# Second-layer expert sums kept in PSUM on top of the residual, final norm read from PSUM, and split weight loads for the last expert

A Trainium2 kernel in raw Bass, reviewed for correctness before it was run.

## The reference

~~~python
import jax, jax.numpy as jnp
from jax import lax
import numpy as np
D_MODEL = 1024
BATCH = 1
SEQ = 256
DEPTH = 2
CHUNK = 64
MIX_WIDTH = D_MODEL
A_HEADS = 4
A_DK = 128
A_DV = 128
B_HEADS = 4
B_DK = 64
B_DV = 128
GLA_RANK = 16
GLA_TAU = 16.0
C_HEADS = 4
C_DK = 64
C_DV = 128
ROPE_BASE = 10000.0
D_WIDTH = 512
D_BLOCKS = 8
D_BLOCK_DIM = D_WIDTH // D_BLOCKS
D_CONV = 4
RGLRU_C = 8.0
MOE_GROUPS = 4
MOE_EXPERTS_PER_GROUP = 8
MOE_N_EXPERTS = MOE_GROUPS * MOE_EXPERTS_PER_GROUP
MOE_TOPK = 2
MOE_DFF = 512
N_EVEN = (DEPTH + 1) // 2
N_ODD = DEPTH // 2
EPS = 1e-6
EVEN_SPLITS = (A_HEADS * A_DK, A_HEADS * A_DK, A_HEADS * A_DV, A_HEADS * A_DV,
               B_HEADS * B_DK, B_HEADS * B_DK, B_HEADS * B_DV, GLA_RANK, B_HEADS * B_DV)
EVEN_IN = sum(EVEN_SPLITS)
ODD_SPLITS = (C_HEADS * C_DK, C_HEADS * C_DK, C_HEADS * C_DV, C_HEADS * C_DV, D_WIDTH, D_WIDTH)
ODD_IN = sum(ODD_SPLITS)
kernel_name = 'hybrid_hgrn2_gla_retnet_rglru_hmoe'
def rms_norm(x, w):
    xf = x.astype(jnp.float32)
    y = xf * lax.rsqrt(jnp.mean(xf * xf, axis=-1, keepdims=True) + EPS)
    return (y * w.astype(jnp.float32)).astype(x.dtype)
def split_cols(t, sizes):
    return jnp.split(t, [int(c) for c in np.cumsum(sizes)[:-1]], axis=-1)
def split_heads(t, n_heads):
    B, L, _ = t.shape
    return t.reshape(B, L, n_heads, -1).transpose(0, 2, 1, 3)
def merge_heads(t):
    B, H, L, d = t.shape
    return t.transpose(0, 2, 1, 3).reshape(B, L, H * d)
def head_norm(o, w, center):
    if center:
        o = o - jnp.mean(o, axis=-1, keepdims=True)
    o = o * lax.rsqrt(jnp.mean(o * o, axis=-1, keepdims=True) + EPS)
    H, dv = o.shape[1], o.shape[3]
    return o * w.astype(jnp.float32).reshape(1, H, 1, dv)
def rope(t, pos):
    half = t.shape[-1] // 2
    inv = ROPE_BASE ** (-jnp.arange(half, dtype=jnp.float32) / half)
    ang = pos[:, None] * inv[None, :]
    cos, sin = jnp.cos(ang), jnp.sin(ang)
    t1, t2 = t[..., :half], t[..., half:]
    return jnp.concatenate([t1 * cos - t2 * sin, t1 * sin + t2 * cos], axis=-1)
def chunked_gla(q, k, v, log_g):
    B, H, L, dk = q.shape
    dv = v.shape[-1]
    n = L // CHUNK
    def to_chunks(t):
        return jnp.moveaxis(t.astype(jnp.float32).reshape(B, H, n, CHUNK, t.shape[-1]), 2, 0)
    causal = jnp.tril(jnp.ones((CHUNK, CHUNK), dtype=bool))[:, :, None]
    def step(S, blk):
        qc, kc, vc, gc = blk
        b = jnp.cumsum(gc, axis=2)
        b_last = b[:, :, -1:, :]
        o_inter = jnp.einsum('bhtd,bhdv->bhtv', qc * jnp.exp(b), S)
        rel = jnp.where(causal, b[:, :, :, None, :] - b[:, :, None, :, :], -jnp.inf)
        scores = jnp.einsum('bhtd,bhsd,bhtsd->bhts', qc, kc, jnp.exp(rel))
        o_intra = jnp.einsum('bhts,bhsv->bhtv', scores, vc)
        S = jnp.exp(b_last)[:, :, 0, :, None] * S + jnp.einsum(
            'bhsd,bhsv->bhdv', kc * jnp.exp(b_last - b), vc)
        return S, o_inter + o_intra
    S0 = jnp.zeros((B, H, dk, dv), jnp.float32)
    _, o = lax.scan(step, S0, (to_chunks(q), to_chunks(k), to_chunks(v), to_chunks(log_g)))
    return jnp.moveaxis(o, 0, 2).reshape(B, H, L, dv)
def even_mixer(h, w_in, lb, gla_w_up, gla_b_up, hgrn_norm_w, gla_norm_w, w_out):
    proj = (h @ w_in).astype(jnp.float32)
    a_q, a_f, a_i, a_g, b_q, b_k, b_v, b_low, b_r = split_cols(proj, EVEN_SPLITS)
    f = lb + (1.0 - lb) * jax.nn.sigmoid(a_f)
    o_a = chunked_gla(split_heads(a_q, A_HEADS), split_heads(1.0 - f, A_HEADS),
                      split_heads(a_i, A_HEADS), split_heads(jnp.log(f), A_HEADS))
    y_a = merge_heads(head_norm(o_a, hgrn_norm_w, False)) * jax.nn.silu(a_g)
    z = b_low @ gla_w_up + gla_b_up
    log_alpha = jax.nn.log_sigmoid(z) / GLA_TAU
    o_b = chunked_gla(split_heads(b_q * B_DK ** -0.5, B_HEADS), split_heads(b_k, B_HEADS),
                      split_heads(b_v, B_HEADS), split_heads(log_alpha, B_HEADS))
    y_b = merge_heads(head_norm(o_b, gla_norm_w, False)) * jax.nn.silu(b_r)
    y = jnp.concatenate([y_a, y_b], axis=-1).astype(h.dtype)
    return y @ w_out
def odd_mixer(h, w_in, ret_norm_w, conv_w, conv_b, w_r, b_r, w_i, b_i, lam, w_out):
    B, L, _ = h.shape
    proj = (h @ w_in).astype(jnp.float32)
    c_q, c_k, c_v, c_g, d_x, d_gate = split_cols(proj, ODD_SPLITS)
    pos = jnp.arange(L, dtype=jnp.float32)
    q = rope(split_heads(c_q, C_HEADS), pos)
    k = rope(split_heads(c_k, C_HEADS), pos) * C_DK ** -0.5
    log_gamma = jnp.log1p(-jnp.exp2(-5.0 - jnp.arange(C_HEADS, dtype=jnp.float32)))
    log_g = jnp.broadcast_to(log_gamma[None, :, None, None], (B, C_HEADS, L, C_DK))
    o_c = chunked_gla(q, k, split_heads(c_v, C_HEADS), log_g)
    y_c = merge_heads(head_norm(o_c, ret_norm_w, True)) * jax.nn.silu(c_g)
    xp = jnp.pad(d_x, ((0, 0), (D_CONV - 1, 0), (0, 0)))
    xc = conv_b
    for j in range(D_CONV):
        xc = xc + xp[:, j:j + L, :] * conv_w[j]
    xb = xc.reshape(B, L, D_BLOCKS, D_BLOCK_DIM)
    r = jax.nn.sigmoid(jnp.einsum('blnd,nde->blne', xb, w_r).reshape(B, L, D_WIDTH) + b_r)
    i = jax.nn.sigmoid(jnp.einsum('blnd,nde->blne', xb, w_i).reshape(B, L, D_WIDTH) + b_i)
    log_a = -RGLRU_C * r * jax.nn.softplus(-lam)
    a = jnp.exp(log_a)
    u = jnp.sqrt(-jnp.expm1(2.0 * log_a)) * (i * xc)
    def combine(left, right):
        a1, b1 = left
        a2, b2 = right
        return a1 * a2, a2 * b1 + b2
    _, hs = lax.associative_scan(combine, (a, u), axis=1)
    y_d = hs * jax.nn.gelu(d_gate)
    y = jnp.concatenate([y_c, y_d], axis=-1).astype(h.dtype)
    return y @ w_out
def hier_moe(h, w_group, b_group, w_expert, b_expert, w1, w3, w2):
    B, L, D = h.shape
    xt = h.reshape(B * L, D)
    g_logits = (xt @ w_group).astype(jnp.float32) + b_group
    g_prob = jax.nn.softmax(g_logits, axis=-1)
    g_idx = jnp.argmax(g_logits, axis=-1)
    g_w = jnp.take_along_axis(g_prob, g_idx[:, None], axis=-1)
    e_logits = ((xt @ w_expert).astype(jnp.float32) + b_expert).reshape(-1, MOE_GROUPS, MOE_EXPERTS_PER_GROUP)
    e_sel = jnp.take_along_axis(e_logits, g_idx[:, None, None], axis=1)[:, 0]
    top_v, top_i = lax.top_k(e_sel, MOE_TOPK)
    top_w = jax.nn.softmax(top_v, axis=-1)
    e_gate = jnp.sum(jax.nn.one_hot(top_i, MOE_EXPERTS_PER_GROUP) * top_w[..., None], axis=1)
    gate = (jax.nn.one_hot(g_idx, MOE_GROUPS)[:, :, None] * e_gate[:, None, :]
            * g_w[:, :, None]).reshape(-1, MOE_N_EXPERTS)
    def expert_step(acc, p):
        w1e, w3e, w2e, ge = p
        hid = jax.nn.silu(xt @ w1e) * (xt @ w3e)
        return acc + ge[:, None].astype(xt.dtype) * (hid @ w2e), None
    out, _ = lax.scan(expert_step, jnp.zeros_like(xt), (w1, w3, w2, gate.T))
    return out.reshape(B, L, D)
def setup_inputs(seed: int = 0) -> dict:
    key = jax.random.key(seed)
    ks = jax.random.split(key, 32)
    f32 = jnp.float32
    def nrm(k, shape, scale):
        return jax.random.normal(k, shape, f32) * scale
    def gain(k, shape):
        return 1.0 + 0.02 * jax.random.normal(k, shape, f32)
    u = jax.random.uniform(ks[18], (N_ODD, D_WIDTH), f32, minval=0.9, maxval=0.999)
    s = u ** (1.0 / RGLRU_C)
    return {
        'x': nrm(ks[0], (BATCH, SEQ, D_MODEL), 1.0),
        'norm_mix': gain(ks[1], (DEPTH, D_MODEL)),
        'norm_ffn': gain(ks[2], (DEPTH, D_MODEL)),
        'norm_final': gain(ks[3], (D_MODEL,)),
        'even_w_in': nrm(ks[4], (N_EVEN, D_MODEL, EVEN_IN), D_MODEL ** -0.5),
        'hgrn_lb_logits': nrm(ks[5], (DEPTH + 1, A_HEADS * A_DK), 0.5),
        'hgrn_norm_w': gain(ks[6], (N_EVEN, A_HEADS * A_DV)),
        'gla_w_up': nrm(ks[7], (N_EVEN, GLA_RANK, B_HEADS * B_DK), GLA_RANK ** -0.5),
        'gla_b_up': nrm(ks[8], (N_EVEN, B_HEADS * B_DK), 0.02),
        'gla_norm_w': gain(ks[9], (N_EVEN, B_HEADS * B_DV)),
        'even_w_out': nrm(ks[10], (N_EVEN, MIX_WIDTH, D_MODEL), MIX_WIDTH ** -0.5),
        'odd_w_in': nrm(ks[11], (N_ODD, D_MODEL, ODD_IN), D_MODEL ** -0.5),
        'ret_norm_w': gain(ks[12], (N_ODD, C_HEADS * C_DV)),
        'conv_w': nrm(ks[13], (N_ODD, D_CONV, D_WIDTH), D_CONV ** -0.5),
        'conv_b': nrm(ks[14], (N_ODD, D_WIDTH), 0.02),
        'rglru_w_r': nrm(ks[15], (N_ODD, D_BLOCKS, D_BLOCK_DIM, D_BLOCK_DIM), D_BLOCK_DIM ** -0.5),
        'rglru_b_r': nrm(ks[16], (N_ODD, D_WIDTH), 0.02),
        'rglru_w_i': nrm(ks[17], (N_ODD, D_BLOCKS, D_BLOCK_DIM, D_BLOCK_DIM), D_BLOCK_DIM ** -0.5),
        'rglru_b_i': nrm(ks[19], (N_ODD, D_WIDTH), 0.02),
        'rglru_lambda': jnp.log(s) - jnp.log1p(-s),
        'odd_w_out': nrm(ks[20], (N_ODD, MIX_WIDTH, D_MODEL), MIX_WIDTH ** -0.5),
        'moe_w_group': nrm(ks[21], (DEPTH, D_MODEL, MOE_GROUPS), D_MODEL ** -0.5),
        'moe_b_group': nrm(ks[22], (DEPTH, MOE_GROUPS), 0.01),
        'moe_w_expert': nrm(ks[23], (DEPTH, D_MODEL, MOE_N_EXPERTS), D_MODEL ** -0.5),
        'moe_b_expert': nrm(ks[24], (DEPTH, MOE_N_EXPERTS), 0.01),
        'moe_w1': nrm(ks[25], (DEPTH, MOE_N_EXPERTS, D_MODEL, MOE_DFF), D_MODEL ** -0.5),
        'moe_w3': nrm(ks[26], (DEPTH, MOE_N_EXPERTS, D_MODEL, MOE_DFF), D_MODEL ** -0.5),
        'moe_w2': nrm(ks[27], (DEPTH, MOE_N_EXPERTS, MOE_DFF, D_MODEL), MOE_DFF ** -0.5),
    }
def reference(x, norm_mix, norm_ffn, norm_final, even_w_in, hgrn_lb_logits, hgrn_norm_w,
              gla_w_up, gla_b_up, gla_norm_w, even_w_out, odd_w_in, ret_norm_w, conv_w, conv_b,
              rglru_w_r, rglru_b_r, rglru_w_i, rglru_b_i, rglru_lambda, odd_w_out,
              moe_w_group, moe_b_group, moe_w_expert, moe_b_expert, moe_w1, moe_w3, moe_w2):
    lb_table = jnp.cumsum(jax.nn.softmax(hgrn_lb_logits.astype(jnp.float32), axis=0), axis=0)
    for l in range(DEPTH):
        j = l // 2
        hn = rms_norm(x, norm_mix[l])
        if l % 2 == 0:
            mix = even_mixer(hn, even_w_in[j], lb_table[l], gla_w_up[j], gla_b_up[j],
                             hgrn_norm_w[j], gla_norm_w[j], even_w_out[j])
        else:
            mix = odd_mixer(hn, odd_w_in[j], ret_norm_w[j], conv_w[j], conv_b[j],
                            rglru_w_r[j], rglru_b_r[j], rglru_w_i[j], rglru_b_i[j],
                            rglru_lambda[j], odd_w_out[j])
        x = x + mix
        x = x + hier_moe(rms_norm(x, norm_ffn[l]), moe_w_group[l], moe_b_group[l],
                         moe_w_expert[l], moe_b_expert[l], moe_w1[l], moe_w3[l], moe_w2[l])
    return rms_norm(x, norm_final)
_drawn_inputs = setup_inputs
def setup_inputs(seed=0):
    import zlib
    import numpy as np
    out = dict(_drawn_inputs(seed))
    spreads = {}
    factors = {'norm_final': 9.001,
     'gla_b_up': 7.286,
     'ret_norm_w': 4.059,
     'rglru_b_r': 53.472,
     'rglru_b_i': 35.578,
     'moe_b_group': 2.748}
    for name, (base, spread) in spreads.items():
        noise = np.random.default_rng([zlib.crc32(name.encode()), seed]).standard_normal(out[name].shape)
        drawn = base * np.exp(spread * noise) if base else spread * noise
        out[name] = __import__('jax').numpy.asarray(drawn.astype(out[name].dtype))
    for name, factor in factors.items():
        out[name] = (out[name] * factor).astype(out[name].dtype)
    return out
~~~

## The kernel before

This version passed the check below.

Parts that the change does not touch are left out, as marked.

~~~python
from contextlib import ExitStack
import numpy as np
import concourse.bass as bass
from concourse import mybir
F32 = mybir.dt.float32
F32R = mybir.dt.float32r
I32 = mybir.dt.int32
U8 = mybir.dt.uint8
BF16 = mybir.dt.bfloat16
ACT = mybir.ActivationFunctionType
ALU = mybir.AluOpType
AX = mybir.AxisListType
P = 128
T = 256
TT = T // P
D = 1024
KC = D // P
EPS = 1e-6
HEADS = 4
CONV = 4
RG_C = 8.0
NG, NE_G = 4, 8
NE = NG * NE_G
ROUTE = NG + NE
FF = 512
PASS = 32
Q = P // PASS
SLOTS = 3
SLOT = 3 * D * FF // P
PIECE = KC * 512
ORDER = (2, 0, 1)
HALF = PIECE // 2
LOW_AT = 7680
LEVELS = (64, 32, 16, 8, 4, 2, 1)
GROUPS = ((0, 0), (1, 0), (0, 1), (1, 1))
OUT_BANKS = ((0, 2, 4, 5), (4, 6, 5, 7))
TURN_BANKS = ((1, 3, 6, 7), (0, 1, 2, 3))
PROJECT_AT = (0, 1, 2, 3, 4, 5, 7)
UNITS = ((1, 0), (1, PIECE), (1, 2 * PIECE), (0, 0))
STEPS = tuple([(n, u, h) for n, u in order for h in range(1 if n == "b_low" else 2)] for order in (
# ... lines 41 to 43 left out
POOL_STEPS = (range(9, 16), ())
SPLIT = ("a_f", "even_out1", "odd_out0")
# ... lines 46 to 48 left out
EVEN_COLS = {"a_q": 0, "a_f": 512, "a_i": 1024, "a_g": 1536, "b_qk": 2048, "b_v": 2560, "b_low": 3072, "b_r": 3088}
ODD_COLS = {"c_qk": 0, "c_v": 512, "c_g": 1024, "d_x": 1536, "d_gate": 2048}
SHAPE_CONSTS = {"ident": 128, "before": 128, "ones": 128, "swap": 128, "rope": 1024, "decay": 1536,
                "iota": 256, "down32": 32, "down4": 4}
VECTORS = {"norm_mix": 16, "norm_ffn": 16, "norm_route": 16, "lb": 12, "even_w": 8, "gla_b": 2, "ret_w": 4, "conv_w": 16,
# ... lines 54 to 87 left out
        self.sem, self.each = sem, each
    def at(self, stage, value):
        return self.sem, self.each * stage + value
def trunk(nc, x_in, even_w_in, even_w_out, odd_w_in, odd_w_out, gla_w_up, rglru_w_r, rglru_w_i,
          moe_w1, moe_w3, moe_w2, norm_final, vectors, shape_consts, masks_in, out):
    const_at, n_const = places(SHAPE_CONSTS)
    vec_at, n_vec = places(VECTORS)
    with ExitStack() as ctx:
        def sb(name, shape, dt=F32):
            return ctx.enter_context(nc.sbuf_tensor(name, shape, dt))
        def sem(name):
            return ctx.enter_context(nc.semaphore(name))
        bank = [ctx.enter_context(nc.psum_tensor(f"bank{i}", [P, 512], F32)) for i in range(8)]
        weights_at = -(-nc.sbuf_base // 32) * 32
        weights = sb("weights", [P, SLOTS, SLOT])
        act_at = -(-nc.sbuf_base // 32) * 32
        act_T = sb("act_T", [P, KC, T])
        y_at = -(-nc.sbuf_base // 32) * 32
        y_T = sb("y_T", [P, KC, T])
        consts = sb("consts", [P, n_const])
        vecs = sb("vecs", [P, n_vec])
        masks = sb("masks", [P, len(LEVELS) * P], U8)
        x = sb("x", [P, TT, D])
        tok = sb("tok", [P, TT, D])
        gates = sb("gates", [P, TT, D])
# ... lines 113 to 124 left out
        spare = sb("spare", [P, 4])
        def const(name, a=0, b=None):
            at, w = const_at[name]
            return consts[:, at + a:at + (w if b is None else b)]
# ... lines 129 to 147 left out
        SA = work(7680, 1536)
        SB = work(9216, 1536)
# ... lines 150 to 162 left out
        SC = work(3072, 1536)
        DXW = T + 4
# ... lines 165 to 263 left out
        got_scaled = sem("got_scaled")
        spread_turned = sem("spread_turned")
        spread_kept = sem("spread_kept")
        up_done = sem("up_done")
        silu_done = sem("silu_done")
        hid_ready = sem("hid_ready")
        hid_turned = sem("hid_turned")
        down_done = sem("down_done")
        y_kept = sem("y_kept")
        scattered = sem("scattered")
        weighed, final_scale, final_set, final_set_v = map(sem, ("weighed", "final_scale", "final_set", "final_set_v"))
        out_stored = sem("out_stored")
        def loads_before(slot, l):
            return l * len([e for e in range(NE) if ORDER[e % 3] == slot])
        def by_group(heads, grp):
            return heads[:, :].rearrange("p (a g h) -> p a g h", a=TT, g=2)[:, :, grp, :]
        pass_count = {}
        def over_experts(eng, l, expert, counts_ready):
            if l == 0:
                pass_count[eng.engine] = eng.alloc_register(f"passes_{eng.engine.name}")
                eng.reg_mov(pass_count[eng.engine], 0)
            n = pass_count[eng.engine]
            counts_ready()
            def one(e, slot, loads):
                tokens = eng.value_load(counts[0:1, bass.ds(e, 1)], min_val=0, max_val=T)
                def passes(body):
# ... lines 290 to 301 left out
        def _(sp_q):
            for a in range(TT):
                sp_q.dma_start(x[:, a, :], x_in[0, a * P:(a + 1) * P, :]).then_inc(x_loaded[a], 16)
            def piece(name, unit, w_in, cols, width=512):
# ... lines 306 to 308 left out
                if name in SPLIT:
                    for half in range(2):
                        part = slice(half * KC // 2, (half + 1) * KC // 2)
                        sp_q.dma_start(dst[:, part, :], src[:, part, :]).then_inc(half_loaded[name, half], 16)
                else:
                    sp_q.dma_start(dst, src).then_inc(piece_loaded[name], 16)
            def out_half(name, unit, w_out, first, half):
                slot, at = UNITS[unit]
                dst = weights[:, slot, at + half * HALF:at + (half + 1) * HALF].rearrange("p (k c) -> p k c", k=2)
                first += 2 * half
                src = w_out[0, first * P:(first + 2) * P, :].rearrange("(k p) c -> p k c", p=P)
                sp_q.dma_start(dst, src).then_inc(half_loaded[name, half], 16)
            def out_weights(name, unit, w_out, first):
                slot, at = UNITS[unit]
                dst = weights[:, slot, at:at + PIECE].rearrange("p (k c) -> p k c", k=4)
                src = w_out[0, first * P:(first + 4) * P, :].rearrange("(k p) c -> p k c", p=P)
                sp_q.dma_start(dst, src).then_inc(piece_loaded[name], 16)
            passes = sp_q.alloc_register("passes_SP")
            sp_q.reg_mov(passes, 0)
            def up_to(e):
                tokens = sp_q.value_load(counts[0:1, bass.ds(e, 1)], min_val=0, max_val=T)
                with sp_q.Fori(0, tokens, PASS):
                    sp_q.reg_add(passes, passes, 1)
                return sp_q.snap(passes, min_val=1, max_val=2 * NE * T // PASS)
            def up_of(slot, w):
                return weights[:, slot, w * PIECE:(w + 1) * PIECE]
            def load_up(l, e, slot):
                for w, src in enumerate((moe_w1, moe_w3)):
                    sp_q.dma_start(up_of(slot, w), src[l, bass.ds(e, 1)].rearrange("o (p k) f -> p (o k f)", k=KC)
                                   ).then_inc(up_loaded[slot], 16)
            def load_down(l, e, slot):
                sp_q.dma_start(weights[:, slot, 2 * PIECE:], moe_w2[l, bass.ds(e, 1)].rearrange("o (p c) d -> p (o c d)", c=Q)
                               ).then_inc(down_loaded[slot], 16)
            def early_up(l):
                sp_q.dma_start(up_of(ORDER[2], 1), moe_w3[l, 2].rearrange("(p k) f -> p (k f)", k=KC)
                               ).then_inc(up_loaded[ORDER[2]], 16)
            def first_experts(l):
                load_up(l, 0, ORDER[0])
                load_down(l, 0, ORDER[0])
                sp_q.wait_ge(*step_done.at(l, last_step(l, ("even_out0", "odd_out1")[l])))
                sp_q.dma_start(up_of(ORDER[2], 0), moe_w1[l, 2].rearrange("(p k) f -> p (k f)", k=KC)
                               ).then_inc(up_loaded[ORDER[2]], 16)
                sp_q.wait_ge(*mix_ready.at(l, 4))
                load_up(l, 1, ORDER[1])
                load_down(l, 1, ORDER[1])
            def take_over(l, e, slot, before):
                sp_q.wait_ge(up_done, before)
                load_up(l, e, slot)
                sp_q.wait_ge(down_done, before)
                load_down(l, e, slot)
            def load_experts(l):
                sp_q.wait_ge(*routed.at(l, 2))
                with sp_q.Fori(1, NE // 3) as i:
                    for s in range(3):
                        take_over(l, 3 * i + s, ORDER[s], up_to(3 * i + (s - 3)))
                for e in range(NE // 3 * 3, NE):
                    take_over(l, e, ORDER[e % 3], up_to(e - 3))
            C = EVEN_COLS
            sp_q.dma_start(consts[:, 0:P], shape_consts[:, 0:P]).then_inc(ident_loaded, 16)
            sp_q.dma_start(vecs[:, :], vectors).then_inc(vecs_loaded, 16)
            piece("a_f", 0, even_w_in, C["a_f"])
            piece("a_q", 1, even_w_in, C["a_q"])
            piece("b_low", None, even_w_in, C["b_low"], P)
            sp_q.dma_start(w_up, gla_w_up[0]).then_inc(w_up_loaded, 16)
            piece("b_qk", 2, even_w_in, C["b_qk"])
            sp_q.dma_start(masks_wide, masks_in).then_inc(masks_loaded, 16)
            piece("a_i", 3, even_w_in, C["a_i"])
            sp_q.dma_start(consts[:, P:], shape_consts[:, P:]).then_inc(consts_loaded, 16)
            sp_q.wait_ge(*step_done.at(0, last_step(0, "a_f")))
            piece("b_v", 0, even_w_in, C["b_v"])
# ... lines 379 to 388 left out
            for half in range(2):
                sp_q.wait_ge(*step_done.at(0, last_step(0, "b_r") - 1 + half))
                out_half("even_out1", 3, even_w_out, 4, half)
            sp_q.wait_ge(*heads_mean.at(0, 2))
            first_experts(0)
            load_experts(0)
            C = ODD_COLS
            sp_q.wait_ge(down_done, up_to(NE - 3))
            piece("d_x", 0, odd_w_in, C["d_x"])
            piece("c_qk", 1, odd_w_in, C["c_qk"])
            piece("d_gate", 2, odd_w_in, C["d_gate"])
            up_to(NE - 2)
            sp_q.wait_ge(down_done, up_to(NE - 1))
            piece("c_g", 3, odd_w_in, C["c_g"])
            sp_q.wait_ge(*step_done.at(1, last_step(1, "d_x")))
# ... lines 404 to 407 left out
            load_down(1, 2, ORDER[2])
            sp_q.wait_ge(*step_done.at(1, last_step(1, "c_v")))
            out_weights("odd_out1", 0, odd_w_out, 4)
            sp_q.wait_ge(ret_kept, 4)
            sp_q.dma_start(const("rope"), norm_final.rearrange("(o d) -> o d", o=1).to_broadcast([P, D])).then_inc(final_w_loaded, 16)
            for half in range(2):
                sp_q.wait_ge(*step_done.at(1, last_step(1, "c_g") - 1 + half))
                out_half("odd_out0", 3, odd_w_out, 0, half)
            sp_q.wait_ge(*heads_mean.at(1, 1))
            sp_q.wait_ge(*y_rest.at(1, 4))
            first_experts(1)
            load_experts(1)
        @block.gpsimd
        def _(pool):
            pool.memset(restart, 1.0).then_inc(pool_set, 1)
            pool.wait_ge(pool_set, 1)
            pool.memset(restart.rearrange("p (n t) -> p n t", t=P)[:, :, 0:1], 0.0).then_inc(pool_set, 1)
            pool.memset(zeros[:, :], 0.0).then_inc(pool_set, 1)
            pool.memset(w_rg[:, :, :, :], 0.0).then_inc(pool_set, 1)
            pool.wait_ge(pool_set, 4)
            for g, w in enumerate((rglru_w_r, rglru_w_i)):
                for half in range(2):
                    pool.dma_start(w_rg[64 * half:64 * half + 64, g, :, 64 * half:64 * half + 64],
                                   w[0, half:8:2].rearrange("m d e -> d m e")).then_inc(rg_loaded, 16)
            def first_half(l):
                _, raw_w, lo, hi = step_parts(l, 1)
                part = slice(0, HALF // 2)
                pool.wait_ge(*hi_set.at(l, 1))
                pool.tensor_tensor(lo[:, part], raw_w[:, part], hi[:, part].bitcast(F32), ALU.subtract).then_inc(first_rest, 1)
            first_half(0)
            pool.wait_ge(masks_loaded, 16)
# ... lines 439 to 447 left out
        def _(pe):
# ... lines 449 to 556 left out
            def even_mixer():
# ... lines 558 to 578 left out
                def scores(i):
                    A = decA[i % 2].rearrange("p (h t) -> p h t", h=HEADS)
                    B = decB[i % 2].rearrange("p (m t) -> p m t", m=2)
# ... lines 582 to 625 left out
                for grp in range(2):
                    for a in range(TT):
                        for h in range(HEADS):
                            blocks = [(0, 0)] if a == 0 else [(2, 0), (1, 1)]
                            for j, (b, src) in enumerate(blocks):
                                S = SAv[:, b, h, :] if grp == 0 else SBv[:, h % 2, b, h // 2, :]
# ... lines 632 to 642 left out
                pe.wait_ge(*y_rest.at(0, 4))
                project_out(0, 16, first=True, midway=lambda: pe.wait_ge(*proj_kept.at(0, 8)))
                project_out(0, 17, midway=turn_second)
                pe.wait_ge(*y_rest.at(0, 8))
                project_out(0, 18)
                finish_out(0, 19)
            def odd_mixer():
# ... lines 650 to 662 left out
                for j in range(2):
                    pe.matmul(bank[4 + j][:, :], const("swap"), raw[:, j * 512:(j + 1) * 512],
                              start=True, stop=True).then_inc(swapped, 1)
                pe.wait_ge(rg_gated, 4)
                for i in (5, 6):
# ... lines 668 to 694 left out
                by_token(1, 10, (0, 1))
                pe.wait_ge(*y_rest.at(1, 4))
                project_out(1, 11, first=True)
                def turn_retention():
                    pe.wait_ge(*y_ready.at(1, 8))
                    pe.wait_ge(*proj_kept.at(1, 4))
                    turn_y(1, 0, 0)
                project_out(1, 12, midway=turn_retention)
                pe.wait_ge(*y_rest.at(1, 8))
                project_out(1, 13)
                finish_out(1, 14)
            def route(l):
                keep_warm(20, 4)
                pe.wait_ge(*chosen_set.at(l, 1))
                pe.wait_ge(consts_loaded, 16)
                pe.matmul(bank[5][:, 0:NE], const("before"), chosen[:, 0, :], start=True, stop=True)
                pe.matmul(bank[5][:, NE:2 * NE], const("before"), chosen[:, 1, :], start=True, stop=False)
                pe.matmul(bank[5][:, NE:2 * NE], const("ones"), chosen[:, 0, :], start=False, stop=True)
                pe.matmul(bank[5][:, 64:64 + NE], const("ones"), chosen[:, 0, :], start=True, stop=False)
                pe.matmul(bank[5][:, 64:64 + NE], const("ones"), chosen[:, 1, :], start=False, stop=True).then_inc(ranks_ready.sem, 1)
            def experts(l):
                def start():
                    keep_warm(4, 4)
                    pe.wait_ge(*routed.at(l, 2))
                    pe.wait_ge(*normed.at(2 * l + 1, 2))
                    for q in range(Q):
                        zero(q)
                def expert(e, slot, loads, passes):
                    up = weights[:, slot, 0:2 * PIECE].rearrange("p (w k f) -> p k w f", w=2, k=KC)
                    down = weights[:, slot, 2 * PIECE:].rearrange("p (c d) -> p c d", c=Q)
                    def body(base, n):
                        pe.wait_ge(picked, 2 * n + 2)
                        for a in range(TT):
                            for q in range(Q):
                                ins = pe.matmul(bank[4][PASS * q:PASS * (q + 1), 0:T], pick[:, a, :], tok[:, a, q * T:(q + 1) * T],
                                                start=(a == 0), stop=(a == TT - 1), tile_position=(0, PASS * q), skip_group_check=True)
                        ins.then_inc(gathered, 1)
                        pe.wait_ge(spread_set, 2 * n + 2)
                        for a in range(TT):
                            ins = pe.transpose(bank[7][:, T + a * P:T + (a + 1) * P], spread[:, a, :], ident)
                        ins.then_inc(spread_turned, 1)
                        pe.wait_ge(got_kept, n + 1)
                        for s in range(2):
                            ins = pe.transpose(bank[5][:, s * P:(s + 1) * P], got[:, s * P:(s + 1) * P], ident)
                        ins.then_inc(got_turned, 1)
                        pe.wait_ge(got_scaled, n + 1)
                        pe.wait_ge(up_loaded[slot], 32 * loads)
                        for k in range(KC):
                            for j in range(Q):
                                ins = pe.matmul(bank[6][PASS * j:PASS * (j + 1), 0:T], got_T[:, k % 2, k // 2, :],
                                                up[:, k, :, j * P:(j + 1) * P], start=(k == 0), stop=(k == KC - 1),
                                                tile_position=(0, PASS * j), skip_group_check=True)
                        ins.then_inc(up_done, 1)
                        pe.wait_ge(spread_kept, n + 1)
                        pe.wait_ge(hid_turned, n + 1)
                        pe.wait_ge(down_loaded[slot], 16 * loads)
                        for c in range(Q):
                            for q in range(Q):
                                ins = pe.matmul(bank[7][PASS * q:PASS * (q + 1), T:2 * T], hid_T[:, c, :],
                                                down[:, c, q * T:(q + 1) * T], start=(c == 0), stop=(c == Q - 1),
                                                tile_position=(0, PASS * q), skip_group_check=True)
                        ins.then_inc(down_done, 1)
                        pe.wait_ge(y_kept, n + 1)
                        for a in range(TT):
                            for q in range(Q):
                                rows = slice(PASS * q, PASS * (q + 1))
                                ins = pe.matmul(bank[q][:, a * T:(a + 1) * T], spread_T[rows, a * P:(a + 1) * P], y_tok[rows, :],
                                                start=False, stop=True, tile_position=(PASS * q, 0), skip_group_check=True)
                        ins.then_inc(scattered, 1)
                    passes(body)
                over_experts(pe, l, expert, start)
# ... lines 766 to 780 left out
        def _(act):
# ... lines 782 to 788 left out
            def square(s, a):
                f(tok[:, a, :], x[:, a, :], ACT.Square, accum_out=sums[:, a:a + 1]).then_inc(squared.sem, 1)
            def norm_root(s):
                act.wait_ge(*mean_set.at(s, 1))
                f(root[:, :], sums[:, :], ACT.Sqrt).then_inc(rooted.sem, 1)
            def norm(s):
                act.wait_ge(pool_set, 3)
                act.activation(spare[:, s // 2:s // 2 + 1], zeros[:, 0:1], ACT.Sqrt)
# ... lines 797 to 803 left out
            def norm_route(l):
# ... lines 805 to 813 left out
                for a in range(TT):
                    f(tok[:, a, :].rearrange("p (k c) -> p c k", k=KC), x[:, a, :].rearrange("p (c k) -> p c k", k=KC),
                      ACT.Copy, scale=scale[:, a:a + 1]).then_inc(normed.sem, 1)
            def norm_scale(s, w):
                for b in (2, 3):
                    act.wait_ge(*turned.at(s // 2, b + 1))
                    for k in (2 * b, 2 * b + 1):
                        f(act_hi[:, k, :], bank[4 + b][:, k % 2 * T:k % 2 * T + T], ACT.Copy,
                          scale=w[:, k:k + 1]).then_inc(scaled_a.sem, 1)
            def y_scale(l, b, at_bank, w):
                act.wait_ge(*y_turned.at(l, b + 1))
                for k in (2 * b, 2 * b + 1):
                    f(y_hi[:, k, :], bank[at_bank][:, k % 2 * T:k % 2 * T + T], ACT.Copy,
                      scale=w[:, k:k + 1]).then_inc(y_scaled_a.sem, 1)
            def round_step(l, i):
                name, raw_w, _, hi = step_parts(l, i)
                act.wait_ge(half_loaded[name, STEPS[l][i - 1][2]] if name in SPLIT else piece_loaded[name], 16)
                before = [j for j in range(1, i) if buffer_of(l, j) == buffer_of(l, i)]
                if before:
                    act.wait_ge(*step_done.at(l, before[-1]))
                act.copy(hi, raw_w).then_inc(hi_set.sem, 1)
            def even_mixer():
# ... lines 836 to 893 left out
                for grp in range(2):
                    for a in range(TT):
                        b = 2 * a + grp
                        act.wait_ge(*heads_ready.at(0, 2 * grp + a + 1))
                        f(work(4608 + 512 * b, 512), bank[b][:, :], ACT.Square).then_inc(heads_squared.sem, 1)
                    if grp == 0:
                        act.wait_ge(*heads_mean.at(0, 1))
                        f(by_group(head_r, 0), by_group(head_ss, 0), ACT.Sqrt).then_inc(heads_root.sem, 1)
                act.wait_ge(*heads_mean.at(0, 2))
                f(by_group(head_r, 1), by_group(head_ss, 1), ACT.Sqrt).then_inc(heads_root.sem, 1)
                y_scale(0, 1, 7, vec("even_w"))
                act.wait_ge(*step_done.at(0, 15))
# ... lines 906 to 911 left out
            def odd_mixer():
# ... lines 913 to 928 left out
                for m in range(4):
                    f(th[:, m * T:(m + 1) * T], rr[:, m * T:(m + 1) * T], ACT.Tanh, scale=sp[:, 0, m:m + 1]).then_inc(th_done, 1)
                act.wait_ge(th_done, 4)
                for m in range(4):
                    f(rr[:, m * T:(m + 1) * T], rr[:, m * T:(m + 1) * T], ACT.Exp, scale=sp[:, 6, m:m + 1]).then_inc(a_done, 1)
                round_step(1, 7)
                f(th, th, ACT.Sqrt).then_inc(th_root, 1)
                act.wait_ge(*step_done.at(1, 6))
                for m, b in enumerate((6, 7, 0, 1)):
                    act.copy(dg[:, m * T:(m + 1) * T], bank[b][:, 0:T]).then_inc(dg_kept, 1)
                round_step(1, 8)
                act.wait_ge(dg_kept, 4)
                f(gl, dg, ACT.Square).then_inc(dg_squared, 1)
                round_step(1, 9)
                act.wait_ge(dg_inner, 1)
                f(gl, gl, ACT.Tanh, scale=(2.0 / np.pi) ** 0.5).then_inc(dg_tanh, 1)
                act.wait_ge(*step_done.at(1, 8))
                for a in range(TT):
                    act.copy(tok[:, a, 0:512], bank[6 + a][:, :]).then_inc(proj_kept.sem, 1)
                for i in (10, 11):
                    round_step(1, i)
                for a in range(TT):
                    act.wait_ge(centred, a + 1)
                    f(tmp[:, a * 512:(a + 1) * 512], gates[:, a, 512:1024], ACT.Square).then_inc(heads_squared.sem, 1)
                act.wait_ge(*heads_mean.at(1, 1))
                f(head_r[:, 0:8], head_ss[:, 0:8], ACT.Sqrt).then_inc(heads_root.sem, 1)
                round_step(1, 12)
                for a in range(TT):
# ... lines 957 to 960 left out
            def route(l):
# ... lines 962 to 964 left out
                act.wait_ge(*pair_gap.at(l, 1))
                f(root[:, :].unsqueeze(2), r_wide[:, 5, :, 5:6], ACT.Exp).then_inc(pair_exped.sem, 1)
            def experts(l):
                def expert(e, slot, loads, passes):
                    def body(base, n):
                        act.wait_ge(gathered, n + 1)
                        act.copy(got[:, :], bank[4][:, 0:T]).then_inc(got_kept, 1)
                        act.wait_ge(spread_turned, n + 1)
                        act.copy(spread_T[:, :], bank[7][:, T:2 * T]).then_inc(spread_kept, 1)
                        act.wait_ge(up_done, n + 1)
                        f(silu[:, :], bank[6][:, 0:P], ACT.Silu).then_inc(silu_done, 1)
                        act.wait_ge(down_done, n + 1)
                        act.copy(y_tok[:, :], bank[7][:, T:2 * T]).then_inc(y_kept, 1)
                    passes(body)
                over_experts(act, l, expert, lambda: act.wait_ge(*routed.at(l, 2)))
            norm(0)
            round_step(0, 1)
            act.wait_ge(vecs_loaded, 16)
            norm_scale(0, vec("norm_mix", 0, 8))
            round_step(0, 2)
            act.wait_ge(lb_set, 1)
            f(lb_e[:, :, :], lb_t[:, :, :], ACT.Exp).then_inc(lb_exped, 1)
            act.wait_ge(lam_set, 1)
            f(sp[:, 1, :], sp[:, 0, :], ACT.Exp, scale=-1.0).then_inc(lam_exped, 1)
            even_mixer()
            norm_route(0)
            route(0)
            experts(0)
            norm(2)
            round_step(1, 1)
            norm_scale(2, vec("norm_mix", 8, 16))
            round_step(1, 2)
            odd_mixer()
            norm_route(1)
            route(1)
            experts(1)
            norm(4)
            act.wait_ge(weighed, 1)
            act.wait_ge(final_scale, 1)
            f(tok[:, 0, :], x[:, 0, :], ACT.Copy, scale=scale[:, 0:1]).then_inc(final_set, 1)
            act.wait_ge(final_set, 1)
            act.dma_start(out[0, 0:P, :], tok[:, 0, :]).then_inc(out_stored, 16)
            act.wait_ge(final_set_v, 1)
            act.dma_start(out[0, P:2 * P, :], tok[:, 1, :]).then_inc(out_stored, 16)
            act.wait_ge(out_stored, 32)
        @block.vector
        def _(dve):
            steps = [0]
            def mark(ins):
                steps[0] += 1
                ins.then_inc(vector_step, 1)
            def link(ins):
                mark(ins)
                dve.wait_ge(vector_step, steps[0])
            ts, stt, tt = dve.tensor_scalar, dve.scalar_tensor_tensor, dve.tensor_tensor
            def norm_mean(s):
                dve.wait_ge(*squared.at(s, 2))
                ts(sums[:, :], sums[:, :], 1.0 / D, EPS, ALU.mult, ALU.add).then_inc(mean_set.sem, 1)
            def norm(s):
                norm_mean(s)
                dve.wait_ge(*rooted.at(s, 1))
# ... lines 1026 to 1029 left out
            def norm_tokens(s, w):
                norm(s)
                for a in range(TT):
                    ts(tok[:, a, :].rearrange("p (k c) -> p c k", k=KC), x[:, a, :].rearrange("p (c k) -> p c k", k=KC),
                       scale[:, a:a + 1], None, ALU.mult).then_inc(normed.sem, 1)
                dve.wait_ge(vecs_loaded, 16)
                if s:
                    rest_step(1, 1)
                for b in (0, 1):
                    dve.wait_ge(*turned.at(s // 2, b + 1))
                    tt(act_hi[:, 2 * b:2 * b + 2, :], bank[4 + b][:, :].rearrange("p (k t) -> p k t", k=2),
                       w[:, 2 * b:2 * b + 2].unsqueeze(2).to_broadcast([P, 2, T]), ALU.mult).then_inc(scaled_v.sem, 1)
                for b in (0, 1):
                    dve.wait_ge(*(scaled_a.at(s // 2, 4) if b else scaled_v.at(s // 2, 2)))
# ... lines 1044 to 1048 left out
            def y_scale(l, b, at_bank, w):
                dve.wait_ge(*y_turned.at(l, b + 1))
                tt(y_hi[:, 2 * b:2 * b + 2, :], bank[at_bank][:, :].rearrange("p (k t) -> p k t", k=2),
                   w[:, 2 * b:2 * b + 2].unsqueeze(2).to_broadcast([P, 2, T]), ALU.mult).then_inc(y_scaled_v.sem, 1)
                dve.wait_ge(*y_scaled_v.at(l, b // 2 + 1))
                for k in range(2 * b, 2 * b + 4):
# ... lines 1055 to 1057 left out
            def rest_step(l, i):
                _, raw_w, lo, hi = step_parts(l, i)
                part = slice(HALF // 2 if i == 1 else 0, None)
                dve.wait_ge(*hi_set.at(l, i))
                tt(lo[:, part], raw_w[:, part], hi[:, part].bitcast(F32), ALU.subtract).then_inc(lo_set.sem, 1)
            def finish_mix(l):
                def add(g):
                    a, h = GROUPS[g]
                    dve.wait_ge(*mix_ready.at(l, g + 1))
                    part = x[:, a, h * 512:(h + 1) * 512]
                    tt(part, part, bank[OUT_BANKS[l][g]][:, :], ALU.add).then_inc(x_added.sem, 1)
                def keep(g):
                    dve.wait_ge(*x_turned.at(l, g + 1))
# ... lines 1071 to 1077 left out
                keep(3)
                dve.wait_ge(*squared.at(2 * l + 1, 2))
                ts(sums[:, :], sums[:, :], 1.0 / D, EPS, ALU.mult, ALU.add).then_inc(mean_set.sem, 1)
                dve.wait_ge(*rooted.at(2 * l + 1, 1))
                dve.reciprocal(scale[:, :], root[:, :]).then_inc(scale_set.sem, 1)
                dve.wait_ge(*logits_ready.at(l, 1))
                dve.tensor_copy(logits_T, bank[OUT_BANKS[l][0]][0:ROUTE, 0:T]).then_inc(logits_kept.sem, 1)
# ... lines 1085 to 1088 left out
            def lower_bound():
                lb = vec("lb").rearrange("p (r h) -> p r h", r=3)
                link(dve.tensor_reduce(lb_e[:, 0, :], lb.rearrange("p r h -> p h r"), AX.X, ALU.max))
                tt(lb_t[:, :, :], lb, lb_e[:, 0:1, :].to_broadcast([P, 3, 4]), ALU.subtract).then_inc(lb_set, 1)
                dve.wait_ge(lb_exped, 1)
                link(dve.tensor_reduce(lb_t[:, 2, :], lb_e[:, :, :].rearrange("p r h -> p h r"), AX.X, ALU.add))
# ... lines 1095 to 1213 left out
            def odd_mixer():
# ... lines 1215 to 1287 left out
                dve.wait_ge(vector_step, steps[0])
                ts(head_ss[:, 0:8], head_ss[:, 0:8], 1.0 / P, EPS, ALU.mult, ALU.add).then_inc(heads_mean.sem, 1)
                dve.wait_ge(*heads_root.at(1, 1))
                link(dve.reciprocal(head_r[:, 0:8], head_r[:, 0:8]))
# ... lines 1292 to 1302 left out
            def route(l):
# ... lines 1304 to 1323 left out
                one_hot(eq, g, col[0], const("down4"), NG)
                tt(gap, g, col[0].to_broadcast([P, TT, NG]), ALU.subtract).then_inc(group_gap.sem, 1)
                link(ts(pen, eq, -1.0, BIG1, ALU.add, ALU.mult))
                for a in range(TT):
# ... lines 1328 to 1346 left out
                dve.wait_ge(*chosen_set.at(l, 1))
                dve.tensor_copy(counts[0:1, :], bank[5][0:1, 64:64 + NE]).then_inc(routed.sem, 1)
                stt(place[:, :, :], bank[5][:, 0:2 * NE].rearrange("p (a e) -> p a e", a=TT), 1.0, chosen[:, :, :],
                    ALU.add, ALU.mult).then_inc(routed.sem, 1)
            def experts(l, w):
                def expert(e, slot, loads, passes):
                    def body(base, n):
                        numbers = const("iota")[:, bass.ds(base.with_bounds(max_val=T - PASS), PASS)]
# ... lines 1355 to 1358 left out
                               place[:, a, bass.ds(e, 1)], gate[:, a, bass.ds(e, 1)], ALU.is_equal, ALU.mult).then_inc(spread_set, 1)
                        dve.wait_ge(got_turned, n + 1)
                        tt(got_T[:, :, :, :], bank[5][:, 0:T].rearrange("p (s q t) -> p s q t", s=2, q=Q),
                           w.rearrange("p (q s) -> p s q", s=2).unsqueeze(3).to_broadcast([P, 2, Q, PASS]),
                           ALU.mult).then_inc(got_scaled, 1)
                        dve.wait_ge(silu_done, n + 1)
                        tt(hid[:, :], silu[:, :], bank[6][:, P:2 * P], ALU.mult).then_inc(hid_ready, 1)
                        dve.wait_ge(hid_ready, n + 1)
                        dve.transpose(hid_T[:, :, :], hid[:, :].rearrange("p (f c) -> p c f", c=Q)).then_inc(hid_turned, 1)
                    passes(body)
                total = over_experts(dve, l, expert, lambda: dve.wait_ge(*routed.at(l, 2)))
                dve.wait_ge(scattered, total)
                for a in range(TT):
                    for q in range(Q):
                        part = x[:, a, q * T:(q + 1) * T]
                        ins = tt(part, part, bank[q][:, a * T:(a + 1) * T], ALU.add)
                        if q % 2:
                            ins.then_inc(x_added.sem, 1)
            for a in range(TT):
                dve.wait_ge(x_loaded[a], 16)
            norm_tokens(0, vec("norm_mix", 0, 8))
            lower_bound()
            softplus_start()
            even_mixer()
            route(0)
            experts(0, vec("norm_ffn", 0, 8))
            norm_tokens(2, vec("norm_mix", 8, 16))
            odd_mixer()
            route(1)
            experts(1, vec("norm_ffn", 8, 16))
            dve.wait_ge(final_w_loaded, 16)
            for a in range(TT):
                dve.wait_ge(*squared.at(4, a + 1))
                if a:
                    norm_mean(4)
                tt(x[:, a, :], x[:, a, :], const("rope"), ALU.mult).then_inc(weighed, 1)
            dve.wait_ge(*rooted.at(4, 1))
            dve.reciprocal(scale[:, :], root[:, :]).then_inc(final_scale, 1)
            dve.wait_ge(final_scale, 1)
            dve.wait_ge(weighed, 2)
            ts(tok[:, 1, :], x[:, 1, :], scale[:, 1:2], None, ALU.mult).then_inc(final_set_v, 1)
def kernel(**inputs):
    import concourse.bacc as bacc
    from concourse.bass_utils import run_bass_kernel_spmd
    a = {name: np.ascontiguousarray(v) for name, v in inputs.items()}
    def chunks(v):
        return v.reshape(P, -1)
    def columns(v):
# ... lines 1407 to 1431 left out
    for name, v in feeds.items():
        arrays[f"in_{name}_dram"] = v
        args.append(nc.dram_tensor(f"in_{name}_dram", v.shape, mybir.dt.from_np(v.dtype), kind="ExternalInput").ap())
    args.append(nc.dram_tensor("out_dram", (1, T, D), F32, kind="ExternalOutput").ap())
# ... lines 1436 to 1439 left out
~~~

## The change

In the second layer the residual `x` is copied by the tensor engine into banks 0 to 3 with an identity matmul during routing. The expert scatters then add onto it there, and the separate vector-engine add disappears. The final norm reads the sums straight from PSUM: scalar takes squares of one half while vector multiplies the other half by `norm_final`, and then they swap. The last expert's weights arrive in halves with their own semaphores so its matmuls can start early, and the two output stores go out from two queues.

~~~diff
--- before.py
+++ after.py
@@ -96,9 +96,13 @@
         def sb(name, shape, dt=F32):
             return ctx.enter_context(nc.sbuf_tensor(name, shape, dt))
         def sem(name):
             return ctx.enter_context(nc.semaphore(name))
-        bank = [ctx.enter_context(nc.psum_tensor(f"bank{i}", [P, 512], F32)) for i in range(8)]
+        sums_of_x = ctx.enter_context(nc.psum_tensor("sums_of_x", [P, Q, 512], F32))
+        bank = [sums_of_x[:, q, :] for q in range(Q)] + [
+            ctx.enter_context(nc.psum_tensor(f"bank{i}", [P, 512], F32)) for i in range(Q, 8)]
+        def x_half(h):
+            return sums_of_x[:, 2 * h:2 * h + 2, :].rearrange("p q (a t) -> p a q t", a=TT)
         weights_at = -(-nc.sbuf_base // 32) * 32
         weights = sb("weights", [P, SLOTS, SLOT])
         act_at = -(-nc.sbuf_base // 32) * 32
         act_T = sb("act_T", [P, KC, T])
@@ -272,8 +276,9 @@
         y_kept = sem("y_kept")
         scattered = sem("scattered")
         weighed, final_scale, final_set, final_set_v = map(sem, ("weighed", "final_scale", "final_set", "final_set_v"))
         out_stored = sem("out_stored")
+        up_begun, down_begun = Staged(sem("up_begun"), 32), Staged(sem("down_begun"), 16)
         def loads_before(slot, l):
             return l * len([e for e in range(NE) if ORDER[e % 3] == slot])
         def by_group(heads, grp):
             return heads[:, :].rearrange("p (a g h) -> p a g h", a=TT, g=2)[:, :, grp, :]
@@ -360,10 +365,26 @@
                 sp_q.wait_ge(*routed.at(l, 2))
                 with sp_q.Fori(1, NE // 3) as i:
                     for s in range(3):
                         take_over(l, 3 * i + s, ORDER[s], up_to(3 * i + (s - 3)))
-                for e in range(NE // 3 * 3, NE):
+                for e in range(NE // 3 * 3, NE - 1):
                     take_over(l, e, ORDER[e % 3], up_to(e - 3))
+                last_expert(l, NE - 1, ORDER[(NE - 1) % 3], up_to(NE - 4))
+            def last_expert(l, e, slot, before):
+                loads = loads_before(slot, l + 1)
+                sp_q.wait_ge(up_loaded[slot], 32 * (loads - 1))
+                sp_q.wait_ge(up_done, before)
+                for half, loaded in enumerate((up_begun.sem, up_loaded[slot])):
+                    part = slice(half * HALF, (half + 1) * HALF)
+                    for w, src in enumerate((moe_w1, moe_w3)):
+                        sp_q.dma_start(up_of(slot, w)[:, part], src[l, e].rearrange("(p k) f -> p (k f)", k=KC)[:, part]
+                                       ).then_inc(loaded, 16)
+                sp_q.wait_ge(down_loaded[slot], 16 * (loads - 1))
+                sp_q.wait_ge(down_done, before)
+                for half, loaded in enumerate((down_begun.sem, down_loaded[slot])):
+                    part = slice(half * HALF, (half + 1) * HALF)
+                    sp_q.dma_start(weights[:, slot, 2 * PIECE:][:, part], moe_w2[l, e].rearrange("(p c) d -> p (c d)", c=Q)[:, part]
+                                   ).then_inc(loaded, 16)
             C = EVEN_COLS
             sp_q.dma_start(consts[:, 0:P], shape_consts[:, 0:P]).then_inc(ident_loaded, 16)
             sp_q.dma_start(vecs[:, :], vectors).then_inc(vecs_loaded, 16)
             piece("a_f", 0, even_w_in, C["a_f"])
@@ -416,8 +437,10 @@
             sp_q.wait_ge(*heads_mean.at(1, 1))
             sp_q.wait_ge(*y_rest.at(1, 4))
             first_experts(1)
             load_experts(1)
+            sp_q.wait_ge(final_set_v, 1)
+            sp_q.dma_start(out[0, P:2 * P, :], tok[:, 1, :]).then_inc(out_stored, 16)
         @block.gpsimd
         def _(pool):
             pool.memset(restart, 1.0).then_inc(pool_set, 1)
             pool.wait_ge(pool_set, 1)
@@ -703,9 +726,14 @@
                 pe.wait_ge(*y_rest.at(1, 8))
                 project_out(1, 13)
                 finish_out(1, 14)
             def route(l):
-                keep_warm(20, 4)
+                if l == 1:
+                    for q in range(Q):
+                        for a in range(TT):
+                            pe.matmul(bank[q][:, a * T:(a + 1) * T], ident, x[:, a, q * T:(q + 1) * T],
+                                      start=True, stop=True, skip_group_check=True)
+                keep_warm(4 if l else 20, 4)
                 pe.wait_ge(*chosen_set.at(l, 1))
                 pe.wait_ge(consts_loaded, 16)
                 pe.matmul(bank[5][:, 0:NE], const("before"), chosen[:, 0, :], start=True, stop=True)
                 pe.matmul(bank[5][:, NE:2 * NE], const("before"), chosen[:, 1, :], start=True, stop=False)
@@ -716,11 +744,13 @@
                 def start():
                     keep_warm(4, 4)
                     pe.wait_ge(*routed.at(l, 2))
                     pe.wait_ge(*normed.at(2 * l + 1, 2))
-                    for q in range(Q):
-                        zero(q)
+                    if l == 0:
+                        for q in range(Q):
+                            zero(q)
                 def expert(e, slot, loads, passes):
+                    last = isinstance(e, int) and e == NE - 1
                     up = weights[:, slot, 0:2 * PIECE].rearrange("p (w k f) -> p k w f", w=2, k=KC)
                     down = weights[:, slot, 2 * PIECE:].rearrange("p (c d) -> p c d", c=Q)
                     def body(base, n):
                         pe.wait_ge(picked, 2 * n + 2)
@@ -737,19 +767,30 @@
                         for s in range(2):
                             ins = pe.transpose(bank[5][:, s * P:(s + 1) * P], got[:, s * P:(s + 1) * P], ident)
                         ins.then_inc(got_turned, 1)
                         pe.wait_ge(got_scaled, n + 1)
-                        pe.wait_ge(up_loaded[slot], 32 * loads)
+                        if last:
+                            keep_warm(8, 4)
+                            pe.wait_ge(*up_begun.at(l, 32))
+                        else:
+                            pe.wait_ge(up_loaded[slot], 32 * loads)
                         for k in range(KC):
+                            if last and k == KC // 2:
+                                pe.wait_ge(up_loaded[slot], 32 * loads)
                             for j in range(Q):
                                 ins = pe.matmul(bank[6][PASS * j:PASS * (j + 1), 0:T], got_T[:, k % 2, k // 2, :],
                                                 up[:, k, :, j * P:(j + 1) * P], start=(k == 0), stop=(k == KC - 1),
                                                 tile_position=(0, PASS * j), skip_group_check=True)
                         ins.then_inc(up_done, 1)
                         pe.wait_ge(spread_kept, n + 1)
                         pe.wait_ge(hid_turned, n + 1)
-                        pe.wait_ge(down_loaded[slot], 16 * loads)
+                        if last:
+                            pe.wait_ge(*down_begun.at(l, 16))
+                        else:
+                            pe.wait_ge(down_loaded[slot], 16 * loads)
                         for c in range(Q):
+                            if last and c == Q // 2:
+                                pe.wait_ge(down_loaded[slot], 16 * loads)
                             for q in range(Q):
                                 ins = pe.matmul(bank[7][PASS * q:PASS * (q + 1), T:2 * T], hid_T[:, c, :],
                                                 down[:, c, q * T:(q + 1) * T], start=(c == 0), stop=(c == Q - 1),
                                                 tile_position=(0, PASS * q), skip_group_check=True)
@@ -975,9 +1016,9 @@
                         f(silu[:, :], bank[6][:, 0:P], ACT.Silu).then_inc(silu_done, 1)
                         act.wait_ge(down_done, n + 1)
                         act.copy(y_tok[:, :], bank[7][:, T:2 * T]).then_inc(y_kept, 1)
                     passes(body)
-                over_experts(act, l, expert, lambda: act.wait_ge(*routed.at(l, 2)))
+                return over_experts(act, l, expert, lambda: act.wait_ge(*routed.at(l, 2)))
             norm(0)
             round_step(0, 1)
             act.wait_ge(vecs_loaded, 16)
             norm_scale(0, vec("norm_mix", 0, 8))
@@ -996,17 +1037,23 @@
             round_step(1, 2)
             odd_mixer()
             norm_route(1)
             route(1)
-            experts(1)
-            norm(4)
-            act.wait_ge(weighed, 1)
+            scatters = experts(1)
+            act.activation(spare[:, 2:3], zeros[:, 0:1], ACT.Sqrt)
+            act.wait_ge(scattered, scatters)
+            for h in range(2):
+                if h:
+                    act.wait_ge(weighed, 1)
+                for a in range(TT):
+                    f(tok[:, a, h * 512:(h + 1) * 512].rearrange("p (q t) -> p q t", q=2), x_half(h)[:, a], ACT.Square,
+                      scale=D ** -0.5, accum_out=head_ss[:, 2 * h + a:2 * h + a + 1]).then_inc(squared.sem, 1)
+            norm_root(4)
+            act.wait_ge(weighed, 2)
             act.wait_ge(final_scale, 1)
             f(tok[:, 0, :], x[:, 0, :], ACT.Copy, scale=scale[:, 0:1]).then_inc(final_set, 1)
             act.wait_ge(final_set, 1)
             act.dma_start(out[0, 0:P, :], tok[:, 0, :]).then_inc(out_stored, 16)
-            act.wait_ge(final_set_v, 1)
-            act.dma_start(out[0, P:2 * P, :], tok[:, 1, :]).then_inc(out_stored, 16)
             act.wait_ge(out_stored, 32)
         @block.vector
         def _(dve):
             steps = [0]
@@ -1367,9 +1414,9 @@
                         dve.transpose(hid_T[:, :, :], hid[:, :].rearrange("p (f c) -> p c f", c=Q)).then_inc(hid_turned, 1)
                     passes(body)
                 total = over_experts(dve, l, expert, lambda: dve.wait_ge(*routed.at(l, 2)))
                 dve.wait_ge(scattered, total)
-                for a in range(TT):
+                for a in range(TT if l == 0 else 0):
                     for q in range(Q):
                         part = x[:, a, q * T:(q + 1) * T]
                         ins = tt(part, part, bank[q][:, a * T:(a + 1) * T], ALU.add)
                         if q % 2:
@@ -1386,13 +1433,16 @@
             odd_mixer()
             route(1)
             experts(1, vec("norm_ffn", 8, 16))
             dve.wait_ge(final_w_loaded, 16)
-            for a in range(TT):
-                dve.wait_ge(*squared.at(4, a + 1))
-                if a:
-                    norm_mean(4)
-                tt(x[:, a, :], x[:, a, :], const("rope"), ALU.mult).then_inc(weighed, 1)
+            for h in (1, 0):
+                if h == 0:
+                    dve.wait_ge(*squared.at(4, 2))
+                tt(x[:, :, h * 512:(h + 1) * 512].rearrange("p a (q t) -> p a q t", q=2), x_half(h),
+                   const("rope")[:, h * 512:(h + 1) * 512].rearrange("p (q t) -> p q t", q=2).unsqueeze(1).to_broadcast([P, TT, 2, T]),
+                   ALU.mult).then_inc(weighed, 1)
+            dve.wait_ge(*squared.at(4, 4))
+            stt(sums[:, :], head_ss[:, 0:2], EPS, head_ss[:, 2:4], ALU.add, ALU.add).then_inc(mean_set.sem, 1)
             dve.wait_ge(*rooted.at(4, 1))
             dve.reciprocal(scale[:, :], root[:, :]).then_inc(final_scale, 1)
             dve.wait_ge(final_scale, 1)
             dve.wait_ge(weighed, 2)
~~~

## The check

The check is the build for the chip, then a run in the instruction-level simulator with its race detector on. The run must end, and the outputs must be finite and agree with the reference within bounds. The ways it can end:

A. it passes
B. a data race: two accesses to the same memory (SBUF, PSUM or DRAM) that nothing orders, a PSUM bank conflict among them
C. a semaphore race: a wait that different increments can meet, or an increment or clear that is not ordered with a wait and can change what the wait sees
D. deadlock or hang: instructions wait on each other for ever, whether the build finds the cycle, the simulator stops, or the run times out
E. NaN or inf turns up in an output or on the way
F. wrong values: finite, but they differ from the reference by more than the check allows
G. a read of memory that was never written or still holds another tile's data, or an access out of bounds
H. the build refuses the kernel: no space, an operand or instruction that the hardware rules do not allow, or a check of the builder such as low-precision accumulation
I. the chip stops the program with an error

## The review, before the run

**Written bits in banks 0 to 3 (highest risk).** In layer 0, `zero(q)` prepares each bank, and the scatters add with `start=False`. In layer 1 `zero(q)` is skipped, and the starting value is now the residual:

`pe.matmul(bank[q][:, a * T:(a + 1) * T], ident, x[:, a, q * T:(q + 1) * T], start=True, stop=True, skip_group_check=True)`

Each bank receives two of these matmuls. `a=0` writes columns 0–255 and `a=1` writes columns 256–511, and both carry `start=True`.

The Trainium skill, page "PSUM — Partial Sum Buffer", says a starting matmul clears the written-bits of the whole 2 KiB bank in the quadrants it writes, while leaving the data. The output covers 128 partitions, so all four quadrants are cleared.

- After `a=0`, the bits of columns 0–255 are set.
- After `a=1`, the bits of 0–255 are clear and those of 256–511 are set.

Nothing visible sets the lower bits again: `keep_warm(…, 4)` appears to target bank 4, and the ranks go to bank 5.

The first scatter with `start=False` therefore overwrites columns 0–255 of every bank and adds in 256–511. Every pass writes all 128 rows for both `a`, with zeros for tokens it did not choose. So tokens 0–127 lose their whole residual at the first pass; later passes add only expert outputs.

The final norm then normalises the expert sum alone for half the tokens. The values stay finite but are far from the reference. `skip_group_check=True` silences any group check. `start=(a == 0)` would have kept the value, because the `a=1` columns would find clear bits and overwrite.

**Order around the x copy.** The earlier transposes in `finish_out` presumably wait for all of `x_added`. The logits matmul needs the turned banks 0–3 already kept. The bank holding the by-token logits is not shown; if it were one of 0–3, the copy would race with the vector engine's routing reads.

**Final norm, bank conflicts.** Scalar and vector both wait on `scattered` for the full pass count.
- Scalar squares h=0 (banks 0, 1) while vector multiplies h=1 (banks 2, 3).
- Scalar takes h=1 after `weighed` 1. Vector takes h=0 after `squared.at(4, 2)`.
- There is no shared bank and no cycle.

**Counts.** Stage 4 is the last stage of `squared` and makes four increments, matching `squared.at(4, 4)`. `mean_set`, `rooted` and `final_scale` each get one. `out_stored` gets 16 from each queue against a wait of 32.

**Norm arithmetic.** `scale=D ** -0.5` under Square sums x²/D. Columns 0:2 and 2:4 of `head_ss` are the two halves for a=0, 1. The `stt` gives mean plus EPS. Safe.

**Shapes.** `x_half(h)` is [P, 2, 2, 256] with three free dimensions, as the existing `got_T` multiply has. Only one tensor input is in PSUM. The accumulator over a two-dimensional free pattern is new, but it is a plain free-axis sum. Four banks plus four single banks fill PSUM exactly.

**Last expert.** e=31 uses slot `ORDER[1]` = 0, with 11 loads per layer.
- `up_begun` gets 32 per layer and `up_loaded` still gets 32. `down_begun` and `down_loaded` get 16 each.
- `HALF` is 2048 columns: four k blocks of 512 for up, two c blocks of 1024 for down. This matches `KC // 2` and `Q // 2`.
- SP waits for the previous loads and for `up_done` and `down_done` before overwriting. `up_to(NE - 4)` keeps the cumulative order.
- `keep_warm(8, 4)` follows the `got_kept` wait, so bank 4 has been read.

**Reuse.** `tok` is overwritten after all gathers, which `scattered` covers. `x` is overwritten after the PE copy, by the same chain. The last write of `tok` follows the squares through `final_scale`.

**Least trusted:** the pair of `start=True` matmuls per bank in `route(1)`.

Chances: A 14%, B 7%, C 2%, D 2%, E 1%, F 70%, G 1%, H 3%, I 0%.
Forecast: F.

## The result

The version gave wrong values.

~~~text
output 0 (1, 256, 1024): relative error 9.447e-01 (under 2e-2 is asked for); farthest at (0, 113, 481): 33.9835090637207 for -24.470226287841797
~~~

## Why

The fault is the pair of copies added to `route` for `l == 1`:

`pe.matmul(bank[q][:, a * T:(a + 1) * T], ident, x[:, a, q * T:(q + 1) * T],`
`          start=True, stop=True, skip_group_check=True)`

The loop runs `a` = 0 and 1 for each `q`, so each of banks 0 to 3 gets two matmuls, both with `start=True`. The first writes columns 0–255 and the second columns 256–511, each on 128 partitions. The Trainium skill's page "PSUM — Partial Sum Buffer" says a starting matmul clears the written-bits, not the data, of the whole bank on every quadrant it writes.

For one bank the order is:

1. The copy with `a=0` clears all bits, stores the residual of tokens 0–127 in columns 0–255 and sets their bits.
2. The copy with `a=1` clears all bits again, stores the residual of tokens 128–255 and sets only columns 256–511. The data in columns 0–255 is intact, but its bits are clear.
3. `zero(q)` is skipped because it now stands under `if l == 0:`.
4. The first expert pass scatters with `start=False`. In columns 0–255 it finds clear bits, overwrites all 128 rows and sets the bits. In columns 256–511 it adds.
5. Later passes add in both halves.

Tokens 0–127 therefore leave the last layer as expert sums without residual, and the final norm rescales them to a normal size.

The message fits. The farthest element, (0, 113, 481), is token 113, so `a=0`, and 481 lies in `q=1`. It sits in bank 1, column 225, partition 113, inside the overwritten half.

The size fits too, if the relative error is a ratio of norms, which is not shown. The final norm gives right and wrong rows about equal length. Half the rows replaced by unrelated rows of equal length would give sqrt(0.5 × 2) = 1. The message has 0.9447, as a slight correlation between the rows would give; all rows wrong in that way would give about 1.41.

The rank matmuls in bank 5 also use `start=True` several times in one bank. They are harmless because each group is finished before the next one starts, and no later matmul adds onto a finished group. The scatters do exactly that to the copies.

No repair is shown. The smallest one is `start=(a == 0)` in the copy (not run). The `a=1` copy would then find its bits clear, overwrite, and leave the bits of both halves set. That cures the cause. The `skip_group_check=True` there switches a group check off; whether that check would have objected is not known.

The split loads of the last expert, the exchanged halves of the final norm and the output store moved to the sync queue play no part in this explanation. One farthest element does not prove them right. The run ended with finite output and no race was reported. Whether the repaired version meets 2e-2 is not settled.

## On a chip

Yes: the chip would lose the residual of the same tokens, silently, since the skill's page on PSUM reports the whole-bank clearing of bits as measured on trn2 and says that such a mistake gives wrong numbers and no error. This kernel itself was not run on a chip.

## The review in hindsight

The review was right in letter and cause. The deciding step was to list the written-bits after each of the two copies: "After `a=1`, the bits of 0–255 are clear and those of 256–511 are set." It then asked what the next `start=False` matmul would do there.

It also checked that nothing visible sets the bits again, and that a scatter writes every row, including those of tokens it did not choose. From these it predicted that tokens 0–127 would lose their residual; the farthest element, token 113, lies in that range.

The order of the copy against the earlier users of banks 0 to 3 was left conditional because those lines are not printed. The run reported no race there. No real flaw shows in the review.

## What to carry to other kernels

When a PSUM bank is seeded by matmuls and later matmuls add to it, write down the written-bits of the whole bank after each `start=True`, not only of the columns it names. Where seeds in disjoint columns share a bank and quadrant, check that no seed after the first one issued there has `start=True`: it would clear the bits of the earlier ones. Where several starts share a bank and quadrant, check that no matmul adds to an earlier group afterwards. Look hardest where a change replaces a zeroing step with a new seed.
